# MoE routing on the token-major layout: router logits, expert choice and slot numbering, and the first expert's one-hot selection moved to the vector engine

A Trainium2 kernel in raw Bass, reviewed for correctness before it was run.

## The reference

~~~python
import jax, jax.numpy as jnp
from jax import lax
import numpy as np
D_MODEL = 1024
BATCH = 1
SEQ = 256
DEPTH = 2
MLA_HEADS = 8
MLA_NOPE = 64
MLA_ROPE = 32
MLA_V = 64
Q_LORA = 384
KV_LORA = 256
DSA_HEADS = 8
DSA_HEAD_DIM = 64
IDX_HEADS = 8
IDX_DIM = 32
TOPK_MAX = 256
D_FF = 2816
N_EXPERTS = 8
TOP_K = 2
D_FF_EXPERT = 3584
ROPE_THETA = 10000.0
Q_BLOCK = 128
NORM_EPS = 1e-5
MAX_POS_OFFSET = 1024
ALPHA = (2 * DEPTH) ** 0.25
BETA = (8 * DEPTH) ** -0.25
N_DENSE = (DEPTH + 1) // 2
N_MOE = DEPTH // 2
IN_SIZES = (
    Q_LORA,
    KV_LORA,
    MLA_ROPE,
    DSA_HEADS * DSA_HEAD_DIM,
    DSA_HEADS * DSA_HEAD_DIM,
    DSA_HEADS * DSA_HEAD_DIM,
    IDX_HEADS * IDX_DIM,
    IDX_DIM,
    IDX_HEADS,
    2 * D_MODEL,
)
D_IN = sum(IN_SIZES)
kernel_name = "hybrid_mla_dsa_deepnorm_moe"
def layer_norm(x, g, b):
    xf = x.astype(jnp.float32)
    mu = jnp.mean(xf, axis=-1, keepdims=True)
    var = jnp.mean(jnp.square(xf - mu), axis=-1, keepdims=True)
    return ((xf - mu) * lax.rsqrt(var + NORM_EPS) * g.astype(jnp.float32) + b.astype(jnp.float32)).astype(x.dtype)
def rms_norm(x, g):
    xf = x.astype(jnp.float32)
    ms = jnp.mean(jnp.square(xf), axis=-1, keepdims=True)
    return (xf * lax.rsqrt(ms + NORM_EPS) * g.astype(jnp.float32)).astype(x.dtype)
def rope(x, pos):
    d = x.shape[-1]
    inv = jnp.power(ROPE_THETA, -jnp.arange(0, d, 2, dtype=jnp.float32) / d)
    ang = pos.astype(jnp.float32)[:, :, None, None] * inv
    c, s = jnp.cos(ang), jnp.sin(ang)
    xf = x.astype(jnp.float32)
    x1, x2 = xf[..., : d // 2], xf[..., d // 2:]
    return jnp.concatenate([x1 * c - x2 * s, x1 * s + x2 * c], axis=-1).astype(x.dtype)
def to_blocks(a):
    B, S = a.shape[:2]
    return jnp.moveaxis(a.reshape((B, S // Q_BLOCK, Q_BLOCK) + a.shape[2:]), 1, 0)
def from_blocks(a):
    nb, B, Q = a.shape[:3]
    return jnp.moveaxis(a, 0, 1).reshape((B, nb * Q) + a.shape[3:])
def split_cols(a):
    idx = np.cumsum(IN_SIZES)[:-1].tolist()
    return jnp.split(a, idx, axis=-1)
def dense_causal_attention(q, k, v):
    S = q.shape[1]
    scale = q.shape[-1] ** -0.5
    key_pos = jnp.arange(S)
    def block(args):
        qb, start = args
        q_pos = start + jnp.arange(Q_BLOCK)
        logits = jnp.einsum('bqhd,bkhd->bhqk', qb, k).astype(jnp.float32) * scale
        logits = jnp.where(key_pos[None, :] <= q_pos[:, None], logits, -jnp.inf)
        p = jax.nn.softmax(logits, axis=-1).astype(v.dtype)
        return jnp.einsum('bhqk,bkhd->bqhd', p, v)
    starts = jnp.arange(0, S, Q_BLOCK)
    return from_blocks(lax.map(block, (to_blocks(q), starts)))
def mla_branch(c_q, c_kv, k_r, pos, g_q, w_uq, g_kv, w_ukv):
    B, S, _ = c_q.shape
    q = (rms_norm(c_q, g_q) @ w_uq).reshape(B, S, MLA_HEADS, MLA_NOPE + MLA_ROPE)
    q = jnp.concatenate([q[..., :MLA_NOPE], rope(q[..., MLA_NOPE:], pos)], axis=-1)
    kv = (rms_norm(c_kv, g_kv) @ w_ukv).reshape(B, S, MLA_HEADS, MLA_NOPE + MLA_V)
    k_nope, v = kv[..., :MLA_NOPE], kv[..., MLA_NOPE:]
    k_rope = rope(k_r[:, :, None, :], pos)
    k = jnp.concatenate([k_nope, jnp.broadcast_to(k_rope, (B, S, MLA_HEADS, MLA_ROPE))], axis=-1)
    o = dense_causal_attention(q, k, v)
    return o.reshape(B, S, MLA_HEADS * MLA_V)
def dsa_branch(q, k, v, q_i, k_i, w_i, pos):
    B, S, _ = q.shape
    n_sel = min(TOPK_MAX, S // 4)
    scale = DSA_HEAD_DIM ** -0.5
    q = rope(q.reshape(B, S, DSA_HEADS, DSA_HEAD_DIM), pos)
    k = rope(k.reshape(B, S, DSA_HEADS, DSA_HEAD_DIM), pos)
    v = v.reshape(B, S, DSA_HEADS, DSA_HEAD_DIM)
    q_i = rope(q_i.reshape(B, S, IDX_HEADS, IDX_DIM), pos)
    k_i = rope(k_i[:, :, None, :], pos)[:, :, 0, :]
    w_i = w_i * ((IDX_HEADS * IDX_DIM) ** -0.5)
    key_pos = jnp.arange(S)
    gather = jax.vmap(lambda a, ix: a[ix])
    def block(args):
        qb, qib, wib, start = args
        q_pos = start + jnp.arange(Q_BLOCK)
        dots = jnp.einsum('bqhd,bsd->bqhs', qib, k_i).astype(jnp.float32)
        score = jnp.einsum('bqh,bqhs->bqs', wib.astype(jnp.float32), jax.nn.relu(dots))
        score = jnp.where(key_pos[None, :] <= q_pos[:, None], score, -jnp.inf)
        _, idx = lax.top_k(score, n_sel)
        valid = idx <= q_pos[None, :, None]
        k_sel = gather(k, idx)
        v_sel = gather(v, idx)
        logits = jnp.einsum('bqhd,bqnhd->bqhn', qb, k_sel).astype(jnp.float32) * scale
        logits = jnp.where(valid[:, :, None, :], logits, -jnp.inf)
        p = jax.nn.softmax(logits, axis=-1).astype(v.dtype)
        return jnp.einsum('bqhn,bqnhd->bqhd', p, v_sel)
    starts = jnp.arange(0, S, Q_BLOCK)
    o = from_blocks(lax.map(block, (to_blocks(q), to_blocks(q_i), to_blocks(w_i), starts)))
    return o.reshape(B, S, DSA_HEADS * DSA_HEAD_DIM)
def mixer_sublayer(x, pos, w_in, g_q, w_uq, g_kv, w_ukv, w_o_mla, w_o_dsa, w_out):
    c_q, c_kv, k_r, dq, dk, dv, iq, ik, iw, gates = split_cols(x @ w_in)
    y_a = mla_branch(c_q, c_kv, k_r, pos, g_q, w_uq, g_kv, w_ukv) @ w_o_mla
    y_b = dsa_branch(dq, dk, dv, iq, ik, iw, pos) @ w_o_dsa
    g = jax.nn.sigmoid(gates.astype(jnp.float32)).astype(x.dtype)
    merged = g[..., :D_MODEL] * y_a + g[..., D_MODEL:] * y_b
    return merged @ w_out
def swiglu(x, w1, w3, w2):
    return (jax.nn.silu(x @ w1) * (x @ w3)) @ w2
def moe_ffn(x, w_router, w1, w3, w2):
    B, S, D = x.shape
    t = x.reshape(B * S, D)
    logits = (t @ w_router).astype(jnp.float32)
    top_val, top_idx = lax.top_k(logits, TOP_K)
    top_w = jax.nn.softmax(top_val, axis=-1)
    comb = jnp.sum(jax.nn.one_hot(top_idx, N_EXPERTS, dtype=jnp.float32) * top_w[..., None], axis=1)
    comb = comb.astype(t.dtype)
    y = jnp.zeros_like(t)
    for e in range(N_EXPERTS):
        y = y + comb[:, e:e + 1] * swiglu(t, w1[e], w3[e], w2[e])
    return y.reshape(B, S, D)
def setup_inputs(seed: int = 0) -> dict:
    key = jax.random.key(seed)
    ks = jax.random.split(key, 24)
    def nrm(k, shape, fan_in, s=1.0):
        return jax.random.normal(k, shape, jnp.float32) * (s * fan_in ** -0.5)
    def gain(k, shape):
        return 1.0 + 0.01 * jax.random.normal(k, shape, jnp.float32)
    x = jax.random.normal(ks[0], (BATCH, SEQ, D_MODEL), jnp.float32)
    offset = jax.random.randint(ks[1], (BATCH, 1), 0, MAX_POS_OFFSET, dtype=jnp.int32)
    positions = offset + jnp.arange(SEQ, dtype=jnp.int32)[None, :]
    return {
        "x": x,
        "positions": positions,
        "w_in": nrm(ks[2], (DEPTH, D_MODEL, D_IN), D_MODEL),
        "mla_q_norm": gain(ks[3], (DEPTH, Q_LORA)),
        "w_uq": nrm(ks[4], (DEPTH, Q_LORA, MLA_HEADS * (MLA_NOPE + MLA_ROPE)), Q_LORA),
        "mla_kv_norm": gain(ks[5], (DEPTH, KV_LORA)),
        "w_ukv": nrm(ks[6], (DEPTH, KV_LORA, MLA_HEADS * (MLA_NOPE + MLA_V)), KV_LORA),
        "w_o_mla": nrm(ks[7], (DEPTH, MLA_HEADS * MLA_V, D_MODEL), MLA_HEADS * MLA_V, BETA),
        "w_o_dsa": nrm(ks[8], (DEPTH, DSA_HEADS * DSA_HEAD_DIM, D_MODEL), DSA_HEADS * DSA_HEAD_DIM, BETA),
        "w_out": nrm(ks[9], (DEPTH, D_MODEL, D_MODEL), D_MODEL, BETA),
        "ln1_g": gain(ks[10], (DEPTH, D_MODEL)),
        "ln1_b": 0.01 * jax.random.normal(ks[11], (DEPTH, D_MODEL), jnp.float32),
        "ln2_g": gain(ks[12], (DEPTH, D_MODEL)),
        "ln2_b": 0.01 * jax.random.normal(ks[13], (DEPTH, D_MODEL), jnp.float32),
        "dense_w1": nrm(ks[14], (N_DENSE, D_MODEL, D_FF), D_MODEL),
        "dense_w3": nrm(ks[15], (N_DENSE, D_MODEL, D_FF), D_MODEL),
        "dense_w2": nrm(ks[16], (N_DENSE, D_FF, D_MODEL), D_FF, BETA),
        "moe_router": nrm(ks[17], (N_MOE, D_MODEL, N_EXPERTS), D_MODEL),
        "moe_w1": nrm(ks[18], (N_MOE, N_EXPERTS, D_MODEL, D_FF_EXPERT), D_MODEL),
        "moe_w3": nrm(ks[19], (N_MOE, N_EXPERTS, D_MODEL, D_FF_EXPERT), D_MODEL),
        "moe_w2": nrm(ks[20], (N_MOE, N_EXPERTS, D_FF_EXPERT, D_MODEL), D_FF_EXPERT, BETA),
    }
def reference(x, positions, w_in, mla_q_norm, w_uq, mla_kv_norm, w_ukv, w_o_mla, w_o_dsa, w_out,
              ln1_g, ln1_b, ln2_g, ln2_b, dense_w1, dense_w3, dense_w2,
              moe_router, moe_w1, moe_w3, moe_w2):
    for l in range(DEPTH):
        h = mixer_sublayer(x, positions, w_in[l], mla_q_norm[l], w_uq[l], mla_kv_norm[l], w_ukv[l],
                           w_o_mla[l], w_o_dsa[l], w_out[l])
        x = layer_norm(ALPHA * x + h, ln1_g[l], ln1_b[l])
        if l % 2 == 0:
            f = swiglu(x, dense_w1[l // 2], dense_w3[l // 2], dense_w2[l // 2])
        else:
            f = moe_ffn(x, moe_router[l // 2], moe_w1[l // 2], moe_w3[l // 2], moe_w2[l // 2])
        x = layer_norm(ALPHA * x + f, ln2_g[l], ln2_b[l])
    return x
_drawn_inputs = setup_inputs
def setup_inputs(seed=0):
    import zlib
    import numpy as np
    out = dict(_drawn_inputs(seed))
    spreads = {}
    factors = {'mla_q_norm': 8.0, 'mla_kv_norm': 8.0, 'ln1_g': 2.971, 'ln2_g': 2.952, 'ln2_b': 3.467}
    for name, (base, spread) in spreads.items():
        noise = np.random.default_rng([zlib.crc32(name.encode()), seed]).standard_normal(out[name].shape)
        drawn = base * np.exp(spread * noise) if base else spread * noise
        out[name] = __import__('jax').numpy.asarray(drawn.astype(out[name].dtype))
    for name, factor in factors.items():
        out[name] = (out[name] * factor).astype(out[name].dtype)
    return out
~~~

## The kernel before

This version passed the check below.

Parts that the change does not touch are left out, as marked.

~~~python
from contextlib import ExitStack
import concourse.bass as bass
from concourse import mybir
ALU = mybir.AluOpType
ACT = mybir.ActivationFunctionType
F32 = mybir.dt.float32
F32R = mybir.dt.float32r
I32 = mybir.dt.int32
AX_X = mybir.AxisListType.X
P = 128
D = 1024
SEQ = 256
T = SEQ // P
DEPTH = 2
KD = D // P
HEADS = 8
NOPE, ROPE, VDIM = 64, 32, 64
QK = NOPE + ROPE
Q_LORA, KV_LORA = 384, 256
DH = 64
IDX_HEADS, IDX_DIM = 8, 32
N_SEL = min(256, SEQ // 4)
D_FF = 2816
EXPERTS = 8
D_FFE = 3584
EPS = 1e-5
ALPHA = (2 * DEPTH) ** 0.25
THETA = 10000.0
C_Q = 0
C_KV = C_Q + Q_LORA
C_KR = C_KV + KV_LORA
C_DQ = C_KR + ROPE
C_DK = C_DQ + HEADS * DH
C_DV = C_DK + HEADS * DH
C_IQ = C_DV + HEADS * DH
C_IK = C_IQ + IDX_HEADS * IDX_DIM
C_IW = C_IK + IDX_DIM
C_GA = C_IW + IDX_HEADS
C_GB = C_GA + D
D_IN = C_GB + D
W = 512
STARTS = sorted(range(0, D_IN, W), key=lambda c: not c <= C_IQ < c + W)
CHUNKS = [(c, min(W, D_IN - c)) for c in STARTS]
NCH = len(CHUNKS)
# ... lines 45 to 47 left out
DENSE = [(0, D_FF % W)] + [(c, W) for c in range(D_FF % W, D_FF, W)]
NG = D_FFE // W
CAP = P
MASKED = -1e30
TAKEN = -3e38
FLOOR = -3.2e38
SCATTER = ((2, 3), (1, 4))
CREDIT = 1
UNUSED = 3e38
ROUND = 1.5 * 2 ** 23
TWO_PI = 6.283185307179586
HALF_PI = TWO_PI / 4
PI_F = 3.1415925
RQ = ROPE // 2
RD = DH // 2
NF = RQ + RD
UNIT = 4 * W
RAW = 7
SPLIT = 3
HEAD, REST = 0, 1
DG = len(DENSE)
PER_DENSE = 6 * DG
# ... lines 70 to 79 left out
MIXER = len(mixer_units(0))
LAYER = MIXER + PER_DENSE
STREAM = mixer_units(0) + ffn_units(DG) + mixer_units(1)
JOB = ffn_units(NG)
FIRST = len(STREAM)
PER_JOB = len(JOB)
HALVES = NCH + 2
EARLY = [FIRST + SPLIT - 1 + RAW + i for i in range(6)]
# ... lines 88 to 95 left out
def build(nc, a, out):
    ctx = ExitStack()
    with ctx:
        def sb(name, shape, dt=F32):
            return ctx.enter_context(nc.sbuf_tensor(name, shape, dt))
        def sem(name):
            return ctx.enter_context(nc.semaphore(name))
# ... lines 103 to 125 left out
        NSM, NPT = 4, 3
# ... lines 127 to 144 left out
        lnp = put("lnp", [P, 2, D], r_kT)
        r_dT = region(2 * 4 * SEQ * 4)
        early = [put(f"early{i}", [P, UNIT], at) for i, at in enumerate(
            (r_att, r_qT, r_dT, r_proj + 24576, r_xT, r_xT + UNIT * 4))]
        dT = put("dT", [P, 2, 4, SEQ], r_dT)
        qTd, kTd = dT[:, 0], dT[:, 1]
        iT = dT[:, 0, 0:3, :]
        causal = fixed("causal", [P, T, SEQ])
        select = fixed("select", [P, T, SEQ])
        score = fixed("score", [P, T, SEQ])
        o_tok = [[proj[:, t, C_DQ + m * W:C_DQ + (m + 1) * W] for t in range(T)] for m in range(2)]
        silu = put("silu", [P, T, W], r_proj)
        hid = put("hid", [P, T, W], r_proj + 4096)
        hT = put("hT", [P, 2, 4, SEQ], r_proj + 8192, F32R)
        xeT = put("xeT", [P, 2, KD, CAP], r_proj + 16384, F32R)
        y = put("y", [P, T, D], r_proj + 24576)
        hT_odd = put("hT_odd", [P, 2, 4, SEQ], r_proj + 16384, F32R)
        oe = put("oe", [P, 2, D], r_dT, F32R)
        pick = put("pick", [P, T, CAP], r_km)
        pickT = put("pickT", [P, SEQ], r_km + 2048, F32R)
        slot_no = put("slot_no", [P, 2 * CAP], r_km + 3072)
        before = put("before", [P, P], r_km + 4096)
        ones = put("ones", [P, P], r_km + 4608)
        wr = put("wr", [P, KD * EXPERTS], r_km + 5120)
        wrs = put("wrs", [P, 2, KD * EXPERTS], r_km + 5376, F32R)
        logitsT = put("logitsT", [EXPERTS, SEQ], r_vm + 1024)
        small = put("small", [P, 192], r_vm)
        rt = small[:, 0:160].rearrange("p (t n) -> p t n", t=T)
        r_list, r_top, r_keys = rt[:, :, 0:16], rt[:, :, 16:24], rt[:, :, 24:32]
        r_sel, r_exp, r_comb, r_pos = (rt[:, :, 32 + 8 * i:40 + 8 * i] for i in range(4))
        r_one = rt[:, :, 72:76]
        cur = small[:, 160:164]
        comb_s = small[:, 164:165]
        ident = fixed("ident", [P, P])
        rope32 = fixed("rope32", [P, T, 2, ROPE])
        rope64 = fixed("rope64", [P, T, 2, DH])
        gcol = fixed("gcol", [P, DEPTH, 5])
        expo = fixed("expo", [P, 1])
        stat = fixed("stat", [P, T, 2, 6])
        mv = fixed("mv", [P, T, 2])
        rstd = fixed("rstd", [P, T, 2])
# ... lines 186 to 189 left out
        rden = fixed("rden", [P, T, HEADS])
        flags = fixed("flags", [1, 64])
        jobs = fixed("jobs", [1, 32], I32)
        assert where[0] <= nc.sbuf_usable_end
        bank = [ctx.enter_context(nc.psum_tensor(f"bank{i}", [P, W], F32)) for i in range(8)]
        landed = [sem(f"landed{i}") for i in range(RAW)]
        landed_early = [sem(f"landed_early{i}") for i in range(len(EARLY))]
        heads_made, rests_made = sem("unit_heads_made"), sem("unit_rests_made")
        x_in, small_in, router_in, lnp_in, out_done = (sem(n) for n in ("x_in", "small_in", "router_in", "lnp_in", "out_done"))
        half_mm, w2_tile, ya_mm, w1_half, w3_half = (sem(n) for n in ("first_halves_mm", "w2_first_tile_mm", "mla_branch_mm", "w1_first_half_mm", "w3_first_half_mm"))
        c_rest, o_rest, m_rest, x_rest, h_rest, gat_rest, wr_ready = (
            sem(n) for n in ("latents_rest", "heads_rest", "merged_rest", "x_rest", "hidden_rest", "gathered_rest", "router_split"))
        consts = sem("consts_ready")
        sin_in, trig_done, tables = sem("sin_in_ready"), sem("trig_done"), sem("rope_tables_ready")
        proj_mm, proj_ev = sem("proj_mm"), sem("proj_evacuated")
        idx_roped, dsa_roped, qm_roped = (sem(n) for n in ("idx_roped", "dsa_roped", "qm_roped"))
        idx_tr, idx_ev, dots_mm, relu_ev, scored, selected = (
            sem(n) for n in ("idx_turned", "idx_evacuated", "dots_mm", "relu_ready", "head_scored", "keys_selected"))
        sq_done, ms_ready, rms_ready, lat_norm, c_tr, c_ev = (
            sem(n) for n in ("squares_summed", "mean_square_ready", "rms_ready", "latents_normed", "latents_turned", "latents_evacuated"))
        uq_mm, uq_ev, ukv_mm, ukv_ev, kr_put = (sem(n) for n in ("uq_mm", "uq_evacuated", "ukv_mm", "ukv_evacuated", "key_rope_placed"))
        dsa_tr, dsa_ev, mq_tr, mq_ev, mk_tr, mk_ev = (
            sem(n) for n in ("dsa_turned", "dsa_evacuated", "mla_q_turned", "mla_q_evacuated", "mla_k_turned", "mla_k_evacuated"))
        qk_mm, row_max, probs, p_tr, p_ev, pv_mm, o_ev = (
            sem(n) for n in ("qk_mm", "row_max_ready", "probs_ready", "probs_turned", "probs_evacuated", "pv_mm", "heads_normed"))
        o_tr, oT_ev, y_mm, merged, m_tr, m_ev, out_mm = (
            sem(n) for n in ("heads_turned", "heads_evacuated", "branches_mm", "merged", "merged_turned", "merged_evacuated", "out_mm"))
        ln_var, ln_rstd, ln_done, x_tr, x_ev = (sem(n) for n in ("ln_variance", "ln_rstd", "ln_done", "x_turned", "x_evacuated"))
        w1_mm, w3_mm, silu_ev, hid_ev, h_tr, h_ev, w2_mm = (
            sem(n) for n in ("w1_mm", "w3_mm", "silu_ready", "hidden_ready", "hidden_turned", "hidden_evacuated", "w2_mm"))
        route_mm, logits_ev, logits_tr, chosen, exp_done, pos_mm, placed, routed = (
            sem(n) for n in ("router_mm", "logits_evacuated", "logits_turned", "experts_chosen", "router_exp_done", "positions_mm", "places_ready", "routed"))
        slot_ids, cur_put, pick_put = (sem(n) for n in ("slot_ids_ready", "expert_column_ready", "pick_ready"))
        gat_mm, gat_ev, comb_tr, comb_ev, oe_ev, oe_rest, sc_mm, y_add = (
            sem(n) for n in ("gather_mm", "gather_evacuated", "pick_turned", "pick_turn_evacuated", "expert_out_ready", "expert_out_rest", "scatter_mm", "y_added"))
        pool_passed = sem("pool_passed_wait")
        dve_step, act_step, pool_step = sem("dve_step"), sem("act_step"), sem("pool_step")
        def number(unit):
            return STREAM.index(unit)
        def used_up(unit):
            kind = unit[0]
            if kind in ("w1", "w3"):
                full, half = (w1_mm, w1_half) if kind == "w1" else (w3_mm, w3_half)
                return (full, T * (unit[1] + 1)) if unit[2] else (half, unit[1] + 1)
            if kind == "w2":
                return w2_mm, 2 * unit[1] + unit[2] + 1
            l = unit[1]
# ... lines 237 to 293 left out
        def make_rest(dve, n):
            k, cols = shape_of(n)
            dve.wait_ge(heads_made, n + 1)
            dve.tensor_tensor(split[:, n % SPLIT, REST, 0:k * cols], raw[:, n % RAW, 0:k * cols],
                              split[:, n % SPLIT, HEAD, 0:k * cols].bitcast(F32), ALU.subtract).then_inc(rests_made, 1)
        def job_head(act, j, m):
            n = FIRST + m
# ... lines 301 to 307 left out
        def job_rest(dve, j, m):
            n = FIRST + m
            dve.wait_ge(heads_made, PER_JOB * j + (n + 1))
            dve.tensor_tensor(split[:, n % SPLIT, REST, :], landing(n, j)[:, :],
                              split[:, n % SPLIT, HEAD, :].bitcast(F32), ALU.subtract).then_inc(rests_made, 1)
        block = ctx.enter_context(nc.Block())
        def crowded_experts(eng, body):
            eng.wait_ge(routed, 1)
            many = eng.value_load(jobs[0:1, 2 * EXPERTS:2 * EXPERTS + 1], min_val=0, max_val=4)
            with eng.If(many > 0):
# ... lines 318 to 329 left out
        def _(sp):
# ... lines 331 to 349 left out
            expert_stream(0, 0)
            with sp.Fori(1, EXPERTS) as e:
                expert_stream(e, e)
            crowded_experts(sp, expert_stream)
            for t in range(T):
                sp.wait_ge(ln_done, 2 * T * (2 * DEPTH - 1) + 2 * (t + 1))
                sp.dma_start(out[0, t * P:(t + 1) * P, :], x[:, t, :]).then_inc(out_done, 16)
            sp.wait_ge(out_done, T * 16)
        def slot_constants(pool):
            pool.wait_ge(merged, 4 * DEPTH)
            pool.memset(r_list[:, :, EXPERTS:16], UNUSED).then_inc(slot_ids, 1)
            pool.memset(ones[:, :], 1.0).then_inc(slot_ids, 1)
            pool.wait_ge(slot_ids, 2)
            pool.affine_select(out=before[:, :], in_=ones[:, :], compare_op=ALU.is_gt, fill=0.0,
                               base=0, pattern=[[1, P]], channel_multiplier=-1).then_inc(slot_ids, 1)
            pool.iota(slot_no[:, :], pattern=[[1, 2 * CAP]], base=0, channel_multiplier=0,
                      allow_small_or_imprecise_dtypes=True).then_inc(slot_ids, 1)
            pool.wait_ge(slot_ids, 4)
        def pool_experts(pool):
            pool.wait_ge(placed, 1)
            def one_hots(j, e, half):
                ids = slot_no[:, half * CAP:(half + 1) * CAP]
                pool.wait_ge(comb_tr, j + CREDIT)
                pool.tensor_copy(cur[:, 0:2], r_pos[:, :, bass.ds(e, 1)].rearrange("p t n -> p (t n)"))
                pool.tensor_copy(cur[:, 2:4], r_comb[:, :, bass.ds(e, 1)].rearrange("p t n -> p (t n)")).then_inc(cur_put, 1)
                pool.wait_ge(cur_put, j + 1)
                pool.wait_ge(gat_mm, 2 * j + CREDIT)
                pool.sem_inc(pool_passed, 1)
                for t in range(T):
                    ins = pool.tensor_scalar(pick[:, t, :], ids, cur[:, t:t + 1], None, ALU.is_equal)
                ins.then_inc(pick_put, 1)
            with pool.Fori(0, EXPERTS) as e:
                one_hots(e, e, 0)
            crowded_experts(pool, lambda j, e: one_hots(j, e, 1))
        @block.gpsimd
        def _(pool):
            n = [0]
            def step(ins):
                n[0] += 1
                ins.then_inc(pool_step, 1)
                pool.wait_ge(pool_step, n[0])
            step(pool.memset(ident[:, :], 0.0))
            step(pool.memset(causal[:, :, :], 0.0))
            step(pool.memset(expo[:, :], -0.5))
            step(pool.affine_select(out=ident[:, :], in_=ident[:, :], compare_op=ALU.not_equal, fill=1.0,
                                    base=0, pattern=[[-1, P]], channel_multiplier=1))
            for t in range(T):
                step(pool.affine_select(out=causal[:, t, :], in_=causal[:, t, :], compare_op=ALU.is_ge, fill=MASKED,
                                        base=t * P, pattern=[[-1, SEQ]], channel_multiplier=1))
            pool.sem_inc(consts, 1)
            for l in range(DEPTH):
                for t in range(T):
                    k = T * l + t + 1
                    pool.wait_ge(ms_ready, k)
                    pool.tensor_tensor(rms[:, t, 2:4], rms[:, t, 0:2], expo[:, :].to_broadcast([P, 2]), ALU.pow).then_inc(rms_ready, 1)
                if l == 1:
                    slot_constants(pool)
# ... lines 407 to 443 left out
            for m, (kind, g, half) in enumerate(ffn_units(DG)):
                if (kind, half) == ("w1", 1):
                    silus(g)
                if (kind, half) == ("w2", 0) and g + 1 < DG:
                    turned(g + 1)
                if (kind, g, half) == ("w1", 1, 0):
                    turned(0)
                if m < PER_DENSE - 1:
                    make_head(act, MIXER + m + SPLIT)
        def router_weights(act):
            act.wait_ge(slot_ids, 4)
            act.dma_start(wr[:, :].rearrange("p (k e) -> p k e", k=KD), a["moe_router"][0].rearrange("(k p) e -> p k e", p=P)).then_inc(router_in, 16)
            act.wait_ge(router_in, 16)
            act.copy(wrs[:, HEAD, :], wr[:, :]).then_inc(wr_ready, 1)
        def act_experts(act):
            act.wait_ge(chosen, 1)
            act.activation(r_exp, r_exp, ACT.Exp).then_inc(exp_done, 1)
            def expert_out(j, h):
                act.wait_ge(w2_mm, 2 * NG * j + (2 * (DG + NG) - 1 + h))
                act.wait_ge(sc_mm, 4 * j + CREDIT)
                act.activation(oe[:, HEAD, h * W:(h + 1) * W], bank[4 + h][:, :], ACT.Copy, scale=comb_s).then_inc(oe_ev, 1)
            def job(j, is_first):
                def turned(g):
                    act.wait_ge(h_tr, NG * j + (T * DG + g + 1))
                    act.copy(hT[:, HEAD, :, slots_of(g)], blocks(bank[6], 4)).then_inc(h_ev, 1)
                if not is_first:
                    for h in range(2):
                        job_head(act, j, h)
                        expert_out(j - 1, h)
                for h in range(2):
                    act.wait_ge(gat_mm, 2 * j + (h + 1 + CREDIT))
# ... lines 475 to 477 left out
                for m, (kind, g, half) in enumerate(JOB):
                    up_end = (kind, half) == ("w1", 1)
                    if up_end:
                        act.wait_ge(w1_mm, NG * j + (T * DG + g + 1))
                        act.wait_ge(hid_ev, NG * j + (T * DG + max(g - 1, 0)))
                        act.activation(silu[:, g % 2, :], bank[2 * (g % 2)][:, :], ACT.Silu).then_inc(silu_ev, 1)
                    if (kind, g, half) == ("w2", NG - 2, 0):
# ... lines 485 to 489 left out
                    if (kind, g, half) == ("w2", 1, 1):
                        act.wait_ge(comb_tr, j + (1 + CREDIT))
                        act.wait_ge(sc_mm, 4 * j + CREDIT)
                        act.copy(pickT[:, :], bank[7][:, 0:SEQ])
                        act.copy(comb_s, bank[7][:, SEQ:SEQ + 1]).then_inc(comb_ev, 1)
                        act.wait_ge(comb_ev, j + (1 + CREDIT))
            act.sem_inc(comb_ev, CREDIT)
# ... lines 497 to 501 left out
        def _(act):
# ... lines 503 to 518 left out
            for l in range(DEPTH):
# ... lines 520 to 550 left out
                def relus(heads):
                    for h in heads:
# ... lines 553 to 556 left out
                        act.activation(relu[:, h % 4, :], bank[4 + h % 4][:, 0:384], ACT.Relu,
                                       scale=float(IDX_HEADS * IDX_DIM) ** -0.5).then_inc(relu_ev, 1)
                def latents_turned():
                    for t in range(T):
# ... lines 561 to 642 left out
        def rest_of(dve, dst, src, done):
            return dve.tensor_tensor(dst[REST], src, dst[HEAD].bitcast(F32), ALU.subtract).then_inc(done, 1)
        def dve_dense(dve, step, layer_norm, add_residual):
            def hidden(g):
# ... lines 647 to 654 left out
            def turned(g):
                k = DENSE[g][1] // P
                for t in range(T):
                    dve.wait_ge(h_ev, T * g + t + 1)
                    rest_of(dve, [hT_of(g)[:, i, 0:k, t * P:(t + 1) * P] for i in (HEAD, REST)], blocks(dense_turn_bank(g, t), k), h_rest)
            for m, (kind, g, half) in enumerate(ffn_units(DG)):
                if (kind, half) == ("w3", 1):
                    hidden(g)
                if (kind, half) == ("w2", 0) and g + 1 < DG:
                    turned(g + 1)
                if (kind, g, half) == ("w1", 1, 0):
                    turned(0)
                if m < PER_DENSE - 2:
                    make_rest(dve, MIXER + m + SPLIT)
            def w2_half(t, h):
                dve.wait_ge(w2_mm if t else w2_tile, 2 * DG - 1 + h)
                add_residual(t, h, 4 + 2 * t + h)
            layer_norm(1, x, w2_half, 2)
        def dve_experts(dve, step):
            dve.wait_ge(slot_ids, 4)
            lg = bank[7][:, 0:T * EXPERTS].rearrange("p (t e) -> p t e", t=T)
            step(dve.memset(r_keys[:, :, 2:8], UNUSED))
            dve.wait_ge(route_mm, 1)
            dve.tensor_copy(logitsT[:, :], bank[6][0:EXPERTS, 0:SEQ]).then_inc(logits_ev, 1)
            dve.wait_ge(logits_tr, 1)
            step(dve.tensor_copy(r_list[:, :, 0:EXPERTS], lg))
            for t in range(T):
                ins = dve.max(r_top[:, t, :], r_list[:, t, 0:EXPERTS])
            step(ins)
            step(dve.tensor_copy(r_keys[:, :, 0:2], r_top[:, :, 0:2]))
            for t in range(T):
                ins = dve.match_replace(out=r_list[:, t, :], in_to_replace=r_keys[:, t, :], in_values=r_list[:, t, :],
                                        imm_value=TAKEN)
            step(ins)
            step(dve.tensor_scalar(r_sel, r_list[:, :, 0:EXPERTS], TAKEN * 0.5, None, ALU.is_lt))
            dve.tensor_tensor(r_exp, lg, r_top[:, :, 0:1].to_broadcast([P, T, EXPERTS]), ALU.subtract).then_inc(chosen, 1)
            step(dve.memset(flags[:, :], 0.0))
            dve.wait_ge(pos_mm, 1)
            pos = bank[6][:, 0:T * EXPERTS].rearrange("p (t e) -> p t e", t=T)
            step(dve.scalar_tensor_tensor(out=r_pos, in0=pos, scalar=1.0, in1=r_sel, op0=ALU.add, op1=ALU.mult))
            step(dve.tensor_scalar(r_pos, r_pos, -1.0, None, ALU.add))
            E = EXPERTS
            over, s1, s2, s4 = (flags[0:1, i * 16:(i + 1) * 16] for i in range(4))
            step(dve.tensor_scalar(over[:, E:2 * E], bank[6][0:1, 2 * E:3 * E], float(CAP), None, ALU.is_gt))
            dve.wait_ge(exp_done, 1)
            step(dve.tensor_tensor(r_exp, r_exp, r_sel, ALU.mult))
            step(dve.reduce_sum(r_one[:, :, 1:2], r_exp, AX_X))
            step(dve.reciprocal(r_one[:, :, 2:3], r_one[:, :, 1:2]))
            dve.tensor_tensor(r_comb, r_exp, r_one[:, :, 2:3].to_broadcast([P, T, EXPERTS]), ALU.mult).then_inc(placed, 1)
            make_rest(dve, FIRST + SPLIT - 1)
            for src, dst, by in ((over, s1, 1), (s1, s2, 2), (s2, s4, 4)):
                step(dve.tensor_tensor(dst[:, E:2 * E], src[:, E:2 * E], src[:, E - by:2 * E - by], ALU.add))
            step(dve.tensor_copy(jobs[0:1, 0:E], over[:, E:2 * E]))
            step(dve.tensor_tensor(jobs[0:1, E:2 * E], s4[:, E:2 * E], over[:, E:2 * E], ALU.subtract))
            step(dve.tensor_copy(jobs[0:1, 2 * E:2 * E + 1], s4[:, 2 * E - 1:2 * E]))
            dve.sem_inc(routed, 1)
            def expert_out_rest(j, h):
                dve.wait_ge(oe_ev, 2 * j + (h + 1 + CREDIT))
                at = slice(h * W, (h + 1) * W)
                dve.scalar_tensor_tensor(out=oe[:, REST, at], in0=bank[4 + h][:, :], scalar=comb_s, in1=oe[:, HEAD, at].bitcast(F32),
                                         op0=ALU.mult, op1=ALU.subtract).then_inc(oe_rest, 1)
            def add_up(j):
                for h in range(2):
                    for t in range(T):
                        dve.wait_ge(sc_mm, 4 * j + (2 * h + t + 1 + CREDIT))
                        dve.tensor_tensor(y[:, t, h * W:(h + 1) * W], y[:, t, h * W:(h + 1) * W], bank[SCATTER[h][t]][:, :], ALU.add).then_inc(y_add, 1)
            def job(j, is_first):
                if not is_first:
# ... lines 723 to 725 left out
                for h in range(2):
                    dve.wait_ge(gat_ev, 2 * j + (h + 1))
                    rest_of(dve, [xeT[:, i, 4 * h:4 * h + 4, :] for i in (HEAD, REST)], blocks(bank[6 + h], 4), gat_rest)
                if not is_first:
                    dve.wait_ge(y_add, 4 * j - 4 + CREDIT)
# ... lines 731 to 758 left out
            add_up(extra + (EXPERTS - 1))
            dve.wait_ge(y_add, 4 * extra + (4 * EXPERTS + CREDIT))
        @block.vector
        def _(dve):
# ... lines 763 to 767 left out
            def angles():
# ... lines 769 to 783 left out
                step(dve.tensor_scalar(trig[:, :, NF:2 * NF], trig[:, :, NF:2 * NF], HALF_PI, None, ALU.add))
                dve.tensor_scalar(trig[:, :, :], trig[:, :, :], PI_F, -PI_F, ALU.min, ALU.max).then_inc(sin_in, 1)
            def rope_tables():
                dve.wait_ge(trig_done, 1)
# ... lines 788 to 793 left out
            def rope(v, t, heads, d, tab, done=None):
                h2 = d // 2
                c_ = tab[:, t, 0:1, :].to_broadcast([P, heads, d])
                A = ropeA[:, 0:heads * d].rearrange("p (h d) -> p h d", h=heads)
                B = ropeB[:, 0:heads * d].rearrange("p (h d) -> p h d", h=heads)
# ... lines 799 to 815 left out
            def half_stats(src, t, h):
                step(dve.bn_stats(stat[:, t, h, :], src[:, t, h * W:(h + 1) * W]))
            def layer_norm(k, src, add, turned=None, between=None):
                def variance(t):
                    step(dve.bn_aggr(mv[:, t, :], stat[:, t, :, :].rearrange("p a b -> p (a b)")))
                    dve.tensor_scalar(rstd[:, t, 0:1], mv[:, t, 1:2], EPS, None, ALU.add).then_inc(ln_var, 1)
                def statistics(t):
                    for h in range(2):
# ... lines 824 to 826 left out
                def normed(t):
# ... lines 828 to 834 left out
                    for h in range(2):
                        at = slice(h * W, (h + 1) * W)
                        dve.scalar_tensor_tensor(out=x[:, t, at], in0=x[:, t, at], scalar=rstd[:, t, 1:2], in1=lnp[:, 1, at],
                                                 op0=ALU.mult, op1=ALU.add).then_inc(ln_done, 1)
                statistics(0)
                normed(0)
# ... lines 841 to 865 left out
            for l in range(DEPTH):
# ... lines 867 to 869 left out
                def latents():
                    for t in range(T):
                        dve.wait_ge(sq_done, T * l + t + 1)
                        step(dve.tensor_scalar(rms[:, t, 0:1], rms[:, t, 0:1], 1.0 / Q_LORA, EPS, ALU.mult, ALU.add))
                        dve.tensor_scalar(rms[:, t, 1:2], rms[:, t, 1:2], 1.0 / KV_LORA, EPS, ALU.mult, ALU.add).then_inc(ms_ready, 1)
                def latents_normed():
                    for t in range(T):
                        dve.wait_ge(rms_ready, T * l + t + 1)
                        dve.tensor_scalar(proj[:, t, C_Q:C_KV], proj[:, t, C_Q:C_KV], rms[:, t, 2:3], None, ALU.mult)
                        dve.tensor_scalar(proj[:, t, C_KV:C_KR], proj[:, t, C_KV:C_KR], rms[:, t, 3:4], None, ALU.mult).then_inc(lat_norm, 1)
                    for t in range(T):
                        rope(heads_of(proj[:, t, C_KR:C_DQ], 1), t, 1, ROPE, rope32)
# ... lines 882 to 885 left out
                def ropes_indexer():
                    dve.wait_ge(proj_ev, T * (NCH * l + 1))
                    for t in range(T):
                        rope(heads_of(proj[:, t, C_IQ:C_IK], IDX_HEADS), t, IDX_HEADS, IDX_DIM, rope32)
                        rope(heads_of(proj[:, t, C_IK:C_IW], 1), t, 1, IDX_DIM, rope32)
                        ik4 = score[:, t, 0:P].rearrange("p (r d) -> p r d", r=4)
                        dve.tensor_copy(ik4, proj[:, t:t + 1, C_IK:C_IW].to_broadcast([P, 4, IDX_DIM])).then_inc(idx_roped, 1)
                def scores(heads):
                    dve.wait_ge(idx_tr, T * (l + 1))
# ... lines 895 to 928 left out
                R = N_SEL // 8
# ... lines 930 to 951 left out
                for t in range(T):
# ... lines 953 to 957 left out
                    dve.tensor_copy(heads_of(km[:, t, :], HEADS)[:, :, NOPE:QK],
                                    proj[:, t:t + 1, C_KR:C_DQ].to_broadcast([P, HEADS, ROPE])).then_inc(kr_put, 1)
                dve.wait_ge(uq_ev, 4 * (l + 1))
                for t in range(T):
# ... lines 962 to 967 left out
                def maxima(u):
# ... lines 969 to 978 left out
                    step(ins)
                    dve.tensor_scalar(mx[:, u, :], mx[:, u, :], -scale, None, ALU.mult).then_inc(row_max, 1)
                def norm_heads(m):
                    dve.wait_ge(pv_mm, 16 * l + 8 * (m + 1))
                    for t in range(T):
                        step(dve.reciprocal(rden[:, t, :], den[:, 8 * m:8 * m + 8, t]))
                        dve.tensor_tensor(heads_of(o_tok[m][t], HEADS), heads_of(bank[4 + 2 * m + t][:, :], HEADS),
                                          rden[:, t, :].unsqueeze(2).to_broadcast([P, HEADS, VDIM]), ALU.mult).then_inc(o_ev, 1)
                for u in range(16):
                    maxima(u)
# ... lines 989 to 999 left out
                def merge(h):
                    for t in range(T):
# ... lines 1002 to 1004 left out
                        step(dve.tensor_tensor(gb, gb, bank[4 * (1 - h) + 2 + t][:, :], ALU.mult))
                        dve.tensor_tensor(ga, ga, gb, ALU.add).then_inc(merged, 1)
                def merged_rest(h):
                    for t in range(T):
# ... lines 1009 to 1030 left out
                else:
                    dve.wait_ge(wr_ready, 1)
                    dve.tensor_tensor(wrs[:, REST, :], wr[:, :], wrs[:, HEAD, :].bitcast(F32), ALU.subtract).then_inc(wr_ready, 1)
                    layer_norm(2, x, out_half, 3, lambda: rest(26 + SPLIT))
                    rest(27 + SPLIT)
                    dve_experts(dve, step)
                    layer_norm(3, y, lambda t, h: None)
        def product(pe, out_, act_, w, first, last):
            pe.matmul(out_, act_[REST], w[HEAD], start=first, stop=False)
            pe.matmul(out_, act_[HEAD], w[HEAD], start=False, stop=False)
            return pe.matmul(out_, act_[HEAD], w[REST], start=False, stop=last)
        def split_ready(pe, n):
            pe.wait_ge(rests_made, n + 1)
        def x_at(k, t):
            return [xT[:, i, k, t * P:(t + 1) * P] for i in (HEAD, REST)]
        def cols(w, k, c0=0, n=None):
            return [v[:, k, c0:(c0 + n if n else None)] for v in w]
        def pe_mixer(pe, l, tp, turn_x, x_split):
# ... lines 1049 to 1053 left out
            def chunk(c, half, t):
# ... lines 1055 to 1057 left out
                if k >= 4 and half == 0:
                    pe.wait_ge(proj_ev, base + k - 3)
                for i in range(4):
                    ins = product(pe, bank[k % 4][:, 0:n], x_at(4 * half + i, t), cols(w, i),
# ... lines 1062 to 1110 left out
            for h in range(2):
                w = unit("uq", l, h)
                for t in range(T):
                    for i in range(3):
                        ins = product(pe, bank[4 + 2 * t + h][:, 0:384], c_at(i, t), cols(w, i), i == 0, i == 2)
                    ins.then_inc(uq_mm, 1)
            pe.wait_ge(proj_ev, base + T * NCH)
            w = unit("ukv", l)
            for t in range(T):
# ... lines 1120 to 1165 left out
            def pv(u):
# ... lines 1167 to 1174 left out
                pe.matmul(bank[5 + 2 * m][:, at], pT[:, u % NPT, P:2 * P], v(0), start=True, stop=False)
                pe.matmul(bank[5 + 2 * m][:, at], pT[:, u % NPT, 2 * P:3 * P], v(1), start=False, stop=True).then_inc(pv_mm, 1)
            for i in range(16 + 3):
                if i < 16:
# ... lines 1179 to 1231 left out
        def pe_dense(pe, tp, turn_x, x_split):
# ... lines 1233 to 1240 left out
            for m, t in [(m, t) for m in range(last) for t in range(T)] + [(last + h, t) for t in range(T) for h in range(2)]:
# ... lines 1242 to 1258 left out
                else:
# ... lines 1260 to 1262 left out
                    for i in range(4):
                        ins = product(pe, bank[2 * t + b][:, 0:n_hid], x_at(4 * half + i, t), cols(w, i),
                                      half == 0 and i == 0, half == 1 and i == 3)
                    if half:
                        ins.then_inc(full, 1)
                    elif t == T - 1:
                        ins.then_inc(first_half, 1)
                    if (kind, g, half, t) == ("w1", 1, 0, T - 1):
                        turn(0)
        def pe_experts(pe, tp, turn_x, x_split):
            w = [wrs[:, i, :].rearrange("p (k e) -> p k e", k=KD) for i in (HEAD, REST)]
            for t in range(T):
                if t:
                    turn_x(3, t)
                x_split(3, t, 0)
                x_split(3, t, 1)
                if t == 0:
                    pe.wait_ge(wr_ready, 2)
                for i in range(KD):
                    x_i, out_ = x_at(i, t), bank[6][0:EXPERTS, t * P:(t + 1) * P]
                    pe.matmul(out_, w[HEAD][:, i, :], x_i[REST], start=(i == 0), stop=False)
                    pe.matmul(out_, w[REST][:, i, :], x_i[HEAD], start=False, stop=False)
                    ins = pe.matmul(out_, w[HEAD][:, i, :], x_i[HEAD], start=False, stop=(i == KD - 1))
            ins.then_inc(route_mm, 1)
            pe.wait_ge(logits_ev, 1)
            for t in range(T):
                ins = pe.transpose(bank[7][:, t * EXPERTS:(t + 1) * EXPERTS], logitsT[:, t * P:(t + 1) * P], ident[0:EXPERTS, 0:EXPERTS])
            ins.then_inc(logits_tr, 1)
            pe.wait_ge(chosen, 1)
            b = bank[6]
            E = EXPERTS
            pe.matmul(b[:, 0:E], before[:, :], r_sel[:, 0, :], start=True, stop=True)
            pe.matmul(b[:, E:2 * E], ones[:, :], r_sel[:, 0, :], start=True, stop=False)
            pe.matmul(b[:, E:2 * E], before[:, :], r_sel[:, 1, :], start=False, stop=True)
            pe.matmul(b[:, 2 * E:3 * E], ones[:, :], r_sel[:, 0, :], start=True, stop=False)
            pe.matmul(b[:, 2 * E:3 * E], ones[:, :], r_sel[:, 1, :], start=False, stop=True).then_inc(pos_mm, 1)
            def scatter(j):
                pe.wait_ge(comb_ev, j + (1 + CREDIT))
                for h in range(2):
                    pe.wait_ge(oe_rest, 2 * j + (h + 1 + CREDIT))
                    for t in range(T):
                        to, slots = bank[SCATTER[h][t]][:, :], pickT[:, t * P:(t + 1) * P]
                        pe.matmul(to, slots, oe[:, REST, h * W:(h + 1) * W], start=True, stop=False)
                        pe.matmul(to, slots, oe[:, HEAD, h * W:(h + 1) * W], start=False, stop=True).then_inc(sc_mm, 1)
            def job(j, is_first):
                g0 = T * DG
                pe.wait_ge(pick_put, j + 1)
                pe.wait_ge(h_rest, NG * j + g0)
                pe.wait_ge(comb_ev, j + CREDIT)
                for h in range(2):
                    for i in range(4):
                        for t in range(T):
                            ins = pe.matmul(bank[6 + h][:, i * P:(i + 1) * P], x[:, t, (4 * h + i) * P:(4 * h + i + 1) * P],
                                            pick[:, t, :], start=(t == 0), stop=(t == T - 1))
                    ins.then_inc(gat_mm, 1)
                if not is_first:
# ... lines 1319 to 1326 left out
                for m, (kind, g, half) in enumerate(JOB):
# ... lines 1328 to 1351 left out
                    if (kind, g, half) == ("w2", 1, 1):
                        for t in range(T):
                            tp(bank[7][:, t * P:(t + 1) * P], pick[:, t, :])
                        pe.wait_ge(cur_put, j + 1)
                        for t in range(T):
                            ins = pe.matmul(bank[7][:, SEQ:SEQ + 1], pick[:, t, :], cur[:, 2 + t:3 + t], start=(t == 0), stop=(t == T - 1))
# ... lines 1358 to 1385 left out
_INS = ["x", "positions", "w_in", "mla_q_norm", "w_uq", "mla_kv_norm", "w_ukv", "w_o_mla", "w_o_dsa", "w_out",
        "ln1_g", "ln1_b", "ln2_g", "ln2_b", "dense_w1", "dense_w3", "dense_w2", "moe_router", "moe_w1", "moe_w3", "moe_w2"]
def kernel(**inputs):
# ... lines 1389 to 1396 left out
    for name, v in given.items():
        arrays[name + "_dram"] = v
        a[name] = nc.dram_tensor(name + "_dram", v.shape, mybir.dt.from_np(v.dtype), kind="ExternalInput").ap()
    out = nc.dram_tensor("out_dram", (1, SEQ, D), F32, kind="ExternalOutput").ap()
# ... lines 1401 to 1404 left out
~~~

## The change

The change shortens the serial path from the last mixer layer norm to the first expert's gather. The router product now uses the token block as the stationary operand, so logits arrive with tokens on partitions and the copy plus transposes through `logitsT` disappear. Slot numbers count from 1, so the product `(pos + 1) * sel` is compared directly and the subtraction is dropped. The vector engine builds expert 0's `pick` and its combine weights, and the Pool loop starts at expert 1. Position counts move to bank 5 so the PE can start on them as soon as `r_sel` is ready.

~~~diff
--- before.py
+++ after.py
@@ -166,9 +166,8 @@
         before = put("before", [P, P], r_km + 4096)
         ones = put("ones", [P, P], r_km + 4608)
         wr = put("wr", [P, KD * EXPERTS], r_km + 5120)
         wrs = put("wrs", [P, 2, KD * EXPERTS], r_km + 5376, F32R)
-        logitsT = put("logitsT", [EXPERTS, SEQ], r_vm + 1024)
         small = put("small", [P, 192], r_vm)
         rt = small[:, 0:160].rearrange("p (t n) -> p t n", t=T)
         r_list, r_top, r_keys = rt[:, :, 0:16], rt[:, :, 16:24], rt[:, :, 24:32]
         r_sel, r_exp, r_comb, r_pos = (rt[:, :, 32 + 8 * i:40 + 8 * i] for i in range(4))
@@ -216,10 +215,10 @@
             sem(n) for n in ("heads_turned", "heads_evacuated", "branches_mm", "merged", "merged_turned", "merged_evacuated", "out_mm"))
         ln_var, ln_rstd, ln_done, x_tr, x_ev = (sem(n) for n in ("ln_variance", "ln_rstd", "ln_done", "x_turned", "x_evacuated"))
         w1_mm, w3_mm, silu_ev, hid_ev, h_tr, h_ev, w2_mm = (
             sem(n) for n in ("w1_mm", "w3_mm", "silu_ready", "hidden_ready", "hidden_turned", "hidden_evacuated", "w2_mm"))
-        route_mm, logits_ev, logits_tr, chosen, exp_done, pos_mm, placed, routed = (
-            sem(n) for n in ("router_mm", "logits_evacuated", "logits_turned", "experts_chosen", "router_exp_done", "positions_mm", "places_ready", "routed"))
+        route_mm, chosen, exp_in, exp_done, pos_mm, placed, routed = (
+            sem(n) for n in ("router_mm", "experts_chosen", "router_exp_in", "router_exp_done", "positions_mm", "places_ready", "routed"))
         slot_ids, cur_put, pick_put = (sem(n) for n in ("slot_ids_ready", "expert_column_ready", "pick_ready"))
         gat_mm, gat_ev, comb_tr, comb_ev, oe_ev, oe_rest, sc_mm, y_add = (
             sem(n) for n in ("gather_mm", "gather_evacuated", "pick_turned", "pick_turn_evacuated", "expert_out_ready", "expert_out_rest", "scatter_mm", "y_added"))
         pool_passed = sem("pool_passed_wait")
@@ -361,9 +360,9 @@
             pool.memset(ones[:, :], 1.0).then_inc(slot_ids, 1)
             pool.wait_ge(slot_ids, 2)
             pool.affine_select(out=before[:, :], in_=ones[:, :], compare_op=ALU.is_gt, fill=0.0,
                                base=0, pattern=[[1, P]], channel_multiplier=-1).then_inc(slot_ids, 1)
-            pool.iota(slot_no[:, :], pattern=[[1, 2 * CAP]], base=0, channel_multiplier=0,
+            pool.iota(slot_no[:, :], pattern=[[1, 2 * CAP]], base=1, channel_multiplier=0,
                       allow_small_or_imprecise_dtypes=True).then_inc(slot_ids, 1)
             pool.wait_ge(slot_ids, 4)
         def pool_experts(pool):
             pool.wait_ge(placed, 1)
@@ -377,9 +376,9 @@
                 pool.sem_inc(pool_passed, 1)
                 for t in range(T):
                     ins = pool.tensor_scalar(pick[:, t, :], ids, cur[:, t:t + 1], None, ALU.is_equal)
                 ins.then_inc(pick_put, 1)
-            with pool.Fori(0, EXPERTS) as e:
+            with pool.Fori(1, EXPERTS) as e:
                 one_hots(e, e, 0)
             crowded_experts(pool, lambda j, e: one_hots(j, e, 1))
         @block.gpsimd
         def _(pool):
@@ -455,9 +454,9 @@
             act.dma_start(wr[:, :].rearrange("p (k e) -> p k e", k=KD), a["moe_router"][0].rearrange("(k p) e -> p k e", p=P)).then_inc(router_in, 16)
             act.wait_ge(router_in, 16)
             act.copy(wrs[:, HEAD, :], wr[:, :]).then_inc(wr_ready, 1)
         def act_experts(act):
-            act.wait_ge(chosen, 1)
+            act.wait_ge(exp_in, 1)
             act.activation(r_exp, r_exp, ACT.Exp).then_inc(exp_done, 1)
             def expert_out(j, h):
                 act.wait_ge(w2_mm, 2 * NG * j + (2 * (DG + NG) - 1 + h))
                 act.wait_ge(sc_mm, 4 * j + CREDIT)
@@ -671,37 +670,38 @@
                 add_residual(t, h, 4 + 2 * t + h)
             layer_norm(1, x, w2_half, 2)
         def dve_experts(dve, step):
             dve.wait_ge(slot_ids, 4)
-            lg = bank[7][:, 0:T * EXPERTS].rearrange("p (t e) -> p t e", t=T)
-            step(dve.memset(r_keys[:, :, 2:8], UNUSED))
+            lg = bank[6][:, 0:T * EXPERTS].rearrange("p (t e) -> p t e", t=T)
+            dve.memset(r_keys[:, :, 2:8], UNUSED)
+            step(dve.memset(flags[:, :], 0.0))
             dve.wait_ge(route_mm, 1)
-            dve.tensor_copy(logitsT[:, :], bank[6][0:EXPERTS, 0:SEQ]).then_inc(logits_ev, 1)
-            dve.wait_ge(logits_tr, 1)
+            for t in range(T):
+                dve.max(r_top[:, t, :], lg[:, t, :])
             step(dve.tensor_copy(r_list[:, :, 0:EXPERTS], lg))
-            for t in range(T):
-                ins = dve.max(r_top[:, t, :], r_list[:, t, 0:EXPERTS])
-            step(ins)
             step(dve.tensor_copy(r_keys[:, :, 0:2], r_top[:, :, 0:2]))
             for t in range(T):
                 ins = dve.match_replace(out=r_list[:, t, :], in_to_replace=r_keys[:, t, :], in_values=r_list[:, t, :],
                                         imm_value=TAKEN)
             step(ins)
-            step(dve.tensor_scalar(r_sel, r_list[:, :, 0:EXPERTS], TAKEN * 0.5, None, ALU.is_lt))
-            dve.tensor_tensor(r_exp, lg, r_top[:, :, 0:1].to_broadcast([P, T, EXPERTS]), ALU.subtract).then_inc(chosen, 1)
-            step(dve.memset(flags[:, :], 0.0))
+            dve.tensor_scalar(r_sel, r_list[:, :, 0:EXPERTS], TAKEN * 0.5, None, ALU.is_lt).then_inc(chosen, 1)
+            dve.tensor_tensor(r_exp, lg, r_top[:, :, 0:1].to_broadcast([P, T, EXPERTS]), ALU.subtract).then_inc(exp_in, 1)
             dve.wait_ge(pos_mm, 1)
-            pos = bank[6][:, 0:T * EXPERTS].rearrange("p (t e) -> p t e", t=T)
+            pos = bank[5][:, 0:T * EXPERTS].rearrange("p (t e) -> p t e", t=T)
             step(dve.scalar_tensor_tensor(out=r_pos, in0=pos, scalar=1.0, in1=r_sel, op0=ALU.add, op1=ALU.mult))
-            step(dve.tensor_scalar(r_pos, r_pos, -1.0, None, ALU.add))
+            for t in range(T):
+                ins = dve.tensor_scalar(pick[:, t, :], slot_no[:, 0:CAP], r_pos[:, t, 0:1], None, ALU.is_equal)
+            ins.then_inc(pick_put, 1)
             E = EXPERTS
             over, s1, s2, s4 = (flags[0:1, i * 16:(i + 1) * 16] for i in range(4))
-            step(dve.tensor_scalar(over[:, E:2 * E], bank[6][0:1, 2 * E:3 * E], float(CAP), None, ALU.is_gt))
+            step(dve.tensor_scalar(over[:, E:2 * E], bank[5][0:1, 2 * E:3 * E], float(CAP), None, ALU.is_gt))
             dve.wait_ge(exp_done, 1)
             step(dve.tensor_tensor(r_exp, r_exp, r_sel, ALU.mult))
             step(dve.reduce_sum(r_one[:, :, 1:2], r_exp, AX_X))
             step(dve.reciprocal(r_one[:, :, 2:3], r_one[:, :, 1:2]))
             dve.tensor_tensor(r_comb, r_exp, r_one[:, :, 2:3].to_broadcast([P, T, EXPERTS]), ALU.mult).then_inc(placed, 1)
+            dve.wait_ge(placed, 1)
+            dve.tensor_copy(cur[:, 2:4], r_comb[:, :, 0:1].rearrange("p t n -> p (t n)")).then_inc(cur_put, 1)
             make_rest(dve, FIRST + SPLIT - 1)
             for src, dst, by in ((over, s1, 1), (s1, s2, 2), (s2, s4, 4)):
                 step(dve.tensor_tensor(dst[:, E:2 * E], src[:, E:2 * E], src[:, E - by:2 * E - by], ALU.add))
             step(dve.tensor_copy(jobs[0:1, 0:E], over[:, E:2 * E]))
@@ -1277,20 +1277,17 @@
                 x_split(3, t, 0)
                 x_split(3, t, 1)
                 if t == 0:
                     pe.wait_ge(wr_ready, 2)
+                out_ = bank[6][:, t * EXPERTS:(t + 1) * EXPERTS]
                 for i in range(KD):
-                    x_i, out_ = x_at(i, t), bank[6][0:EXPERTS, t * P:(t + 1) * P]
-                    pe.matmul(out_, w[HEAD][:, i, :], x_i[REST], start=(i == 0), stop=False)
-                    pe.matmul(out_, w[REST][:, i, :], x_i[HEAD], start=False, stop=False)
-                    ins = pe.matmul(out_, w[HEAD][:, i, :], x_i[HEAD], start=False, stop=(i == KD - 1))
+                    x_i = x_at(i, t)
+                    pe.matmul(out_, x_i[REST], w[HEAD][:, i, :], start=(i == 0), stop=False)
+                    pe.matmul(out_, x_i[HEAD], w[REST][:, i, :], start=False, stop=False)
+                    ins = pe.matmul(out_, x_i[HEAD], w[HEAD][:, i, :], start=False, stop=(i == KD - 1))
             ins.then_inc(route_mm, 1)
-            pe.wait_ge(logits_ev, 1)
-            for t in range(T):
-                ins = pe.transpose(bank[7][:, t * EXPERTS:(t + 1) * EXPERTS], logitsT[:, t * P:(t + 1) * P], ident[0:EXPERTS, 0:EXPERTS])
-            ins.then_inc(logits_tr, 1)
             pe.wait_ge(chosen, 1)
-            b = bank[6]
+            b = bank[5]
             E = EXPERTS
             pe.matmul(b[:, 0:E], before[:, :], r_sel[:, 0, :], start=True, stop=True)
             pe.matmul(b[:, E:2 * E], ones[:, :], r_sel[:, 0, :], start=True, stop=False)
             pe.matmul(b[:, E:2 * E], before[:, :], r_sel[:, 1, :], start=False, stop=True)
~~~

## The check

The check is the build for the chip, then a run in the instruction-level simulator with its race detector on. The run must end, and the outputs must be finite and agree with the reference within bounds. The ways it can end:

A. it passes
B. a data race: two accesses to the same memory (SBUF, PSUM or DRAM) that nothing orders, a PSUM bank conflict among them
C. a semaphore race: a wait that different increments can meet, or an increment or clear that is not ordered with a wait and can change what the wait sees
D. deadlock or hang: instructions wait on each other for ever, whether the build finds the cycle, the simulator stops, or the run times out
E. NaN or inf turns up in an output or on the way
F. wrong values: finite, but they differ from the reference by more than the check allows
G. a read of memory that was never written or still holds another tile's data, or an access out of bounds
H. the build refuses the kernel: no space, an operand or instruction that the hardware rules do not allow, or a check of the builder such as low-precision accumulation
I. the chip stops the program with an error

## The review, before the run

**Router product.** `pe.matmul(out_, x_i[REST], w[HEAD][:, i, :], ...)` has a 128x128 stationary operand, an 8-column moving operand and a 128x8 output. That is the operand order of `product`, with the same F32R tensors and the same three partial products, so precision is unchanged. The t=0 group closes before t=1 issues its `start`. Per the Trainium skill's "PSUM — Partial Sum Buffer", that `start` clears written-bits and not data, so the t=0 columns survive. The old code also put both groups in one bank.

**Bank 6.** The PE writes it and `route_mm` releases the DVE. The last DVE read is `dve.tensor_tensor(r_exp, lg, ...)`. The gather overwrites bank 6 only after `pe.wait_ge(pick_put, j + 1)`. For job 0 that increment sits on a later DVE instruction, so the read is finished. Safe.

**Bank 5.** The PE writes positions after `chosen`. By then the DVE has finished layer norm 2, and `x_split(3, 1, ..)` has been met. The DVE reads `pos` and then `over`; the `over` read comes after `pick_put`, so the PE may already be gathering. The gather uses banks 6 and 7. Bank 5 is next written by the w2 product. That product follows the up projections, which need `gat_rest`, and the DVE issues `gat_rest` after `over`. Safe, and the reason the move off bank 6 is needed.

**DVE read-after-write.**
- `r_top` and `r_list` are covered by the `step` on the copy.
- The `r_keys` memset is covered by the `step` on `flags`.
- `r_sel` is reread only after `pos_mm`, which follows the PE's wait on `chosen`.
- `r_pos` is stepped before it serves as a pointer scalar.
- `r_comb` is covered by `dve.wait_ge(placed, 1)`.

The Trainium skill's "VectorE: DVE Perf Modes" says such waits are needed; none is missing.

**ACT.** It waits `exp_in`, which is attached to the write of `r_exp`. The DVE waits `exp_done` only after issuing `pick`, and PE job 0 also needs the `comb_ev` credit that ACT gives after Exp. There is no cycle.

**Counts.**
- `pick_put` and `cur_put` get 1 from the DVE, then one per Pool job. Pool's e=1 waits `cur_put >= 2`, which is the DVE's 1 plus its own 1.
- Pool cannot increment early. It first needs `comb_tr >= 2` (credit plus job 0), and the PE raises that after its own `cur_put >= 1` wait. Later, `gat_mm >= 3` is credit plus two.
- These waits also order Pool's overwrites of `pick` and `cur` behind job 0's reads.
- Crowded jobs from j=8 see the same totals as before.

**Values.** A chosen token holds 1..256 and an unchosen one holds 0. `slot_no` is now 1..256, so 0 matches nothing. Half 1 compares with 129..256, and `over` still uses raw totals. `cur[:, 0:2]` is not written for job 0, but only Pool reads it, after writing it itself. The PE reads only `cur[:, 2 + t]`.

**Memory and legality.** `pick` lies in `r_km`. Its use is ordered after the mixer by `slot_ids`, which Pool raises after `merged >= 4*DEPTH`. `max` gets eight PSUM elements per token block. Each DVE instruction has at most one PSUM tensor input.

**Least trust.** `pool.sem_inc(pool_passed, 1)` used to fire for job 0 and no longer does. No visible line waits on it. The start of the PE job is fully shown, and it waits only on `pick_put`, `h_rest` and `comb_ev`. A wait in an omitted part with the old count could hang. The omitted credits on `gat_mm` and `comb_tr` also matter: if Pool gave them, their order against job 0 would be lost. ACT crediting its own `comb_ev` suggests each producer does the same, so PE program order would hold.

Chances: A 0.80, B 0.05, C 0.04, D 0.05, E 0.01, F 0.02, G 0.01, H 0.02, I 0.00.

Forecast: A

## The result

The version passed the check.

## An earlier try

An earlier version of this change failed with a data race:

~~~text
PsumBankConflict: PSUM bank conflict (core 0): PE WRITE(bank7) and the earlier DVE READ(bank7) both use PSUM bank 7, partitions 0-31, and nothing orders them: the earlier instruction is DVE instruction #717 and engine PE is only synchronized with DVE instructions through #716. Two engines may not access one 2048-byte PSUM bank within the same 32-partition quadrant at the same time, reads included and whether or not their bytes overlap (here partitions 0-0 on DVE and 0-127 on PE): the bank is one single-ported RAM per partition and the hardware does not arbitrate. On trn2 the NEFF runs to completion and NRT reports TRAINIUM_NC_ERROR_TYPE_PSUM_COLLISION (NRT_EXEC_COMPLETED_WITH_ERR, code 1004), a colliding read can return corrupted data and a colliding Activation or DVE write is mostly dropped; measured for every pairing of a PE write, an Activation read or write and a DVE read or write in one block, clean across quadrants and across banks. Order the two with a semaphore wait, or put them on different banks. (neuron-cc's scheduler fences such pairs, in a pass concourse does not run; Tile serializes the accesses to each PSUM bank.)
[cut]
~~~

From that version to this one:

~~~diff
--- before.py
+++ after.py
@@ -680,26 +680,26 @@
             step(dve.tensor_copy(r_list[:, :, 0:EXPERTS], lg))
             step(dve.tensor_copy(r_keys[:, :, 0:2], r_top[:, :, 0:2]))
             for t in range(T):
                 ins = dve.match_replace(out=r_list[:, t, :], in_to_replace=r_keys[:, t, :], in_values=r_list[:, t, :],
                                         imm_value=TAKEN)
             step(ins)
             dve.tensor_scalar(r_sel, r_list[:, :, 0:EXPERTS], TAKEN * 0.5, None, ALU.is_lt).then_inc(chosen, 1)
             dve.tensor_tensor(r_exp, lg, r_top[:, :, 0:1].to_broadcast([P, T, EXPERTS]), ALU.subtract).then_inc(exp_in, 1)
             dve.wait_ge(pos_mm, 1)
-            pos = bank[7][:, 0:T * EXPERTS].rearrange("p (t e) -> p t e", t=T)
+            pos = bank[5][:, 0:T * EXPERTS].rearrange("p (t e) -> p t e", t=T)
             step(dve.scalar_tensor_tensor(out=r_pos, in0=pos, scalar=1.0, in1=r_sel, op0=ALU.add, op1=ALU.mult))
             for t in range(T):
                 ins = dve.tensor_scalar(pick[:, t, :], slot_no[:, 0:CAP], r_pos[:, t, 0:1], None, ALU.is_equal)
             ins.then_inc(pick_put, 1)
             E = EXPERTS
             over, s1, s2, s4 = (flags[0:1, i * 16:(i + 1) * 16] for i in range(4))
-            step(dve.tensor_scalar(over[:, E:2 * E], bank[7][0:1, 2 * E:3 * E], float(CAP), None, ALU.is_gt))
+            step(dve.tensor_scalar(over[:, E:2 * E], bank[5][0:1, 2 * E:3 * E], float(CAP), None, ALU.is_gt))
             dve.wait_ge(exp_done, 1)
             step(dve.tensor_tensor(r_exp, r_exp, r_sel, ALU.mult))
             step(dve.reduce_sum(r_one[:, :, 1:2], r_exp, AX_X))
             step(dve.reciprocal(r_one[:, :, 2:3], r_one[:, :, 1:2]))
             dve.tensor_tensor(r_comb, r_exp, r_one[:, :, 2:3].to_broadcast([P, T, EXPERTS]), ALU.mult).then_inc(placed, 1)
             dve.wait_ge(placed, 1)
             dve.tensor_copy(cur[:, 2:4], r_comb[:, :, 0:1].rearrange("p t n -> p (t n)")).then_inc(cur_put, 1)
             make_rest(dve, FIRST + SPLIT - 1)
             for src, dst, by in ((over, s1, 1), (s1, s2, 2), (s2, s4, 4)):
@@ -1280,19 +1280,19 @@
                     pe.wait_ge(wr_ready, 2)
                 out_ = bank[6][:, t * EXPERTS:(t + 1) * EXPERTS]
                 for i in range(KD):
                     x_i = x_at(i, t)
                     pe.matmul(out_, x_i[REST], w[HEAD][:, i, :], start=(i == 0), stop=False)
                     pe.matmul(out_, x_i[HEAD], w[REST][:, i, :], start=False, stop=False)
                     ins = pe.matmul(out_, x_i[HEAD], w[HEAD][:, i, :], start=False, stop=(i == KD - 1))
             ins.then_inc(route_mm, 1)
             pe.wait_ge(chosen, 1)
-            b = bank[7]
+            b = bank[5]
             E = EXPERTS
             pe.matmul(b[:, 0:E], before[:, :], r_sel[:, 0, :], start=True, stop=True)
             pe.matmul(b[:, E:2 * E], ones[:, :], r_sel[:, 0, :], start=True, stop=False)
             pe.matmul(b[:, E:2 * E], before[:, :], r_sel[:, 1, :], start=False, stop=True)
             pe.matmul(b[:, 2 * E:3 * E], ones[:, :], r_sel[:, 0, :], start=True, stop=False)
             pe.matmul(b[:, 2 * E:3 * E], ones[:, :], r_sel[:, 1, :], start=False, stop=True).then_inc(pos_mm, 1)
             def scatter(j):
                 pe.wait_ge(comb_ev, j + (1 + CREDIT))
                 for h in range(2):
~~~

## Which parts matter

Each of these was run through the same check:

- the change without its part at lines 689 to 698 (from `step(dve.tensor_scalar(r_sel, r_list[:, :, 0:EXPERTS], TAKEN * 0.5, No`) of the kernel before: deadlocked ("DeadlockException: Deadlock detected! / simulate(): machine quiescent with 18 timeline(s) still parked — deadlock: /   core 0 I-1047: parked on SemWait { wait: SyncWait { sync_type: semaphore, id: 195, ant_name: Some("places_ready"), wait_mode: sem_ge_imm, wait_value: Some(1), wait_reg: None }, receive_overhead_ns: 8 }")

## Why

**Bank for the position counts.** The earlier try kept everything else and put `pos`, the `over` read and `b` on bank 7. It failed with "PE WRITE(bank7) and the earlier DVE READ(bank7)". The report gives the DVE side as partitions 0-0 and says PE was synchronized only through #716. That fits `over`, which reads `bank[..][0:1, 2 * E:3 * E]` and is the next DVE instruction after the second `pick` write.

`ins.then_inc(pick_put, 1)` sits on that second `pick` write. The PE waits `pe.wait_ge(pick_put, j + 1)` and then gathers into `bank[6 + h]`, so banks 6 and 7. On bank 7 the gather could start while `over` still read the counts. On bank 5 it touches nothing that `over` reads.

The printed diff between the failing and the passing version changes only this bank number, so that pair of runs settles the point. Bank 6 would have met the same gather (not run).

**Next writer of bank 5.** The scatter uses `((2, 3), (1, 4))` and the `silu` reads show the `w1` products on banks 0 and 2; the lines that place the `w3` products are left out. The w2 output lies on banks 4 and 5, as `bank[4 + h]` in `expert_out` shows. The w2 product needs the hidden block, which needs the gathered tokens. The DVE issues `gat_rest` after `over` in its own program. The PE lines that carry this are among those left out; the race detector found nothing there.

**`chosen` raised earlier.** It now rides on the write of `r_sel`, before the last read of `lg` by `dve.tensor_tensor(r_exp, lg, ...)`. The PE may therefore write positions while the DVE still reads bank 6. That is harmless because positions and logits are in different banks. The gather, which does write bank 6, waits for `pick_put`, raised later by the DVE.

**`exp_in`.** ACT can no longer use `chosen`, since `r_exp` is not yet written then, so it waits `act.wait_ge(exp_in, 1)`. The run with lines 689 to 698 put back has no instruction that raises `exp_in`. By the code, ACT stands at that wait, before the Exp that raises `exp_done`. The DVE's `dve.wait_ge(exp_done, 1)` stands before the instruction that raises `placed`. Pool's `pool.wait_ge(placed, 1)` opens `pool_experts`. The tool names one parked wait, on "places_ready", which fits this chain. It is a missing increment and not a cycle. The same run also lacks the DVE's `pick_put`, but nothing on the way to `placed` waits for that, so the parked wait points to `exp_in`. Whether the loss of `pick_put` alone would hang was not run.

**Two producers of `pick` and `cur`.** The DVE gives `pick_put` and `cur_put` one increment each for expert 0. Pool's loop starts at 1, so the waits `j + 1` keep their totals. For e=1 Pool first waits `comb_tr` for 2 and `gat_mm` for 3, which puts its overwrites after expert 0's readers. Leaving Pool's loop at 0 would have added an increment to each and rewritten the same buffers (not run).

**Numbering.** `(pos + 1) * sel` is 0 for an unchosen token, and `slot_no` now has `base=1`, so 0 matches no slot. With `base=0` every unchosen token would match slot 0 (not run). `over` uses raw counts and needs no shift.

**DVE reads of its own results.** `r_pos` is stepped before it is a pointer scalar. `dve.wait_ge(placed, 1)` precedes the copy of `r_comb` into `cur`. The `r_sel` reread follows `pos_mm`, which follows `chosen`.

**Not settled.** Nothing shows whether this input filled any expert past `CAP`, so the crowded jobs may not have run. Nothing shows any gain in time.

## On a chip

The pass does not show that a chip run agrees, or that it is faster; no hardware run is shown. The Trainium skill's "PSUM — Partial Sum Buffer" supports VectorE reading PSUM directly and a `start` clearing written-bits but not data, on which the two logit groups in bank 6 rely. For `max` in particular taking its input from PSUM on silicon, nothing is shown.

## The review in hindsight

The forecast was right, and the deciding step was in the bank 5 paragraph: "the `over` read comes after `pick_put`, so the PE may already be gathering." That is the overlap that broke the earlier try on bank 7, and the review closed it by listing the gather's banks as 6 and 7.

It called this "the reason the move off bank 6 is needed". That is true but only part of the constraint: on bank 6 the position writes could also meet the last read of `lg` (not run), and bank 7 is equally barred, as the earlier run proved.

The place it trusted least, the lost `pool_passed` increment for job 0, hung nothing in the run. It also separated `exp_in` from `chosen` correctly; the wait parked in the run with the part put back is one that a missing `exp_in` increment leaves.

## What to carry to other kernels

When a semaphore is moved to an earlier instruction so that another engine can start sooner, list the reads and writes the first engine still makes after it, and check them against every PSUM bank the released engine touches next. A one-partition read of a few columns falls under the same rule as a full one, since the bank and the 32-partition quadrant are what count. When a wait is split in two, check that each new semaphore has an increment on the path its waiter depends on.
